# A change to a kernel

A Trainium2 kernel in Tile for eight cores. Each change is traced through the code before it is run; then its result is given, and at the end why.

## The inputs

From the reference program:

~~~python
D_MODEL = 1024
BATCH = 1
SEQ = 1024
DEPTH = 1
D_MIX = D_MODEL
GDN_HEADS = 4
GDN_DK = 128
GDN_DV = 128
MLSTM_HEADS = 4
MLSTM_DK = 128
MLSTM_DV = 128
N_DIR = 2
CONV_K = 5
CHUNK = 64
PEER_HEADS = 8
PEER_NKEYS = 128
PEER_N = PEER_NKEYS * PEER_NKEYS
PEER_DKEY = 256
PEER_TOPK = 16
PEER_BLOCK = 128
EPS = 1e-6
GDN_QK = GDN_HEADS * GDN_DK
GDN_V = GDN_HEADS * GDN_DV
ML_QK = MLSTM_HEADS * MLSTM_DK
ML_V = MLSTM_HEADS * MLSTM_DV
SPLIT_SIZES = (GDN_QK, GDN_QK, GDN_V, GDN_V, N_DIR * GDN_HEADS, N_DIR * GDN_HEADS,
               ML_QK, ML_QK, ML_V, ML_V, N_DIR * MLSTM_HEADS, N_DIR * MLSTM_HEADS)
D_IN = sum(SPLIT_SIZES)
kernel_name = "hybrid_gdn_mlstm_peer_block"
_drawn_inputs = setup_float32
def setup_float32(seed: int = 0) -> dict:
    key = jax.random.key(0)
    ks = jax.random.split(key, 20)
    f32 = jnp.float32
    nrm = lambda k, shp, sc: jax.random.normal(k, shp, f32) * sc
    dt = jnp.exp(jax.random.uniform(ks[5], (DEPTH, N_DIR, GDN_HEADS), f32,
                                    np.log(1e-3).astype(np.float32), np.log(1e-1).astype(np.float32)))
    return {
        "x": nrm(ks[0], (BATCH, SEQ, D_MODEL), 1.0),
        "norm1_g": 1.0 + nrm(ks[1], (DEPTH, D_MODEL), 0.02),
        "w_in": nrm(ks[2], (DEPTH, D_MODEL, D_IN), D_MODEL ** -0.5),
        "conv_w": nrm(ks[3], (DEPTH, 2 * GDN_QK + GDN_V, CONV_K), CONV_K ** -0.5),
        "gdn_a_log": jnp.log(jax.random.uniform(ks[4], (DEPTH, N_DIR, GDN_HEADS), f32, 1.0, 16.0)),
        "gdn_dt_bias": jnp.log(jnp.expm1(dt)),
        "gdn_norm_g": 1.0 + nrm(ks[6], (DEPTH, GDN_DV), 0.02),
        "mlstm_i_bias": nrm(ks[7], (DEPTH, N_DIR, MLSTM_HEADS), 0.1),
        "mlstm_f_bias": jax.random.uniform(ks[8], (DEPTH, N_DIR, MLSTM_HEADS), f32, 3.0, 6.0),
        "mlstm_norm_g": 1.0 + nrm(ks[9], (DEPTH, ML_V), 0.02),
        "w_out": nrm(ks[10], (DEPTH, D_MIX, D_MODEL), D_MIX ** -0.5),
        "norm2_g": 1.0 + nrm(ks[11], (DEPTH, D_MODEL), 0.02),
        "peer_wq": nrm(ks[12], (DEPTH, D_MODEL, PEER_HEADS * PEER_DKEY), D_MODEL ** -0.5),
        "peer_keys": nrm(ks[13], (DEPTH, PEER_HEADS, 2, PEER_NKEYS, PEER_DKEY // 2), (PEER_DKEY // 2) ** -0.5),
        "peer_u": nrm(ks[14], (DEPTH, PEER_N, D_MODEL), D_MODEL ** -0.5),
        "peer_v": nrm(ks[15], (DEPTH, PEER_N, D_MODEL), PEER_HEADS ** -0.5),
        "normf_g": 1.0 + nrm(ks[16], (D_MODEL,), 0.02),
    }
def setup_float32(seed=0):
    import zlib
    import numpy as np
    out = dict(_drawn_inputs(seed))
    spreads = {}
    factors = {'gdn_norm_g': 35.623,
     'mlstm_i_bias': 7.752,
     'mlstm_norm_g': 41.871,
     'normf_g': 23.404,
     'norm2_g': 16.866}
    for name, (base, spread) in spreads.items():
        noise = np.random.default_rng([zlib.crc32(name.encode()), seed]).standard_normal(out[name].shape)
        drawn = base * np.exp(spread * noise) if base else spread * noise
        out[name] = __import__('jax').numpy.asarray(drawn.astype(out[name].dtype))
    for name, factor in factors.items():
        out[name] = (out[name] * factor).astype(out[name].dtype)
    return out
def setup_inputs():
    return {k: jnp.asarray(v).astype(jnp.bfloat16) for k, v in setup_float32(0).items()}
~~~

## The kernel

This version passes the check below. Parts that the changes do not touch are left out, as marked.

~~~python
import numpy as np
import concourse.bass as bass
import concourse.tile as tile
from concourse import mybir
from concourse.kernels.custom_comms.mesh import tile_mesh_allgather_device, tile_mesh_alltoall_device
dt = mybir.dt
F32, F16, BF, I32 = dt.float32, dt.float16, dt.bfloat16, dt.int32
ALU = mybir.AluOpType
ACT = mybir.ActivationFunctionType
AX = mybir.AxisListType
GROUPS = [list(range(8))]
ALL = ("core_a", "core_b", "hbm")
EPS = 1e-6
DBG = None
def input_shard_spec():
    return {"peer_u": (None, ALL, None), "peer_v": (None, ALL, None)}
def _consts():
# ... lines 18 to 36 left out
    core = np.zeros((8, 128, 16), np.float32)
    for pid in range(8):
        h, d = pid // 2, pid % 2
        core[pid, :, 0] = d
        core[pid, :, 1] = 1 - d
        core[pid, :, 2 + d * 4 + h] = 1
        for j in range(4):
            core[pid, 8 * j + d * 4 + h, 10 + j] = 1
# ... lines 45 to 49 left out
    return c16, c32, perm, core, ci
def kernel(tc, ins, outs):
    nc = tc.nc
    T, V, S, G, Y = nc.tensor, nc.vector, nc.scalar, nc.gpsimd, nc.sync
# ... lines 54 to 56 left out
    permd = nc.inline_tensor(permn, name="permd")
    cored = nc.inline_tensor(coren, name="cored")
    cid = nc.inline_tensor(cin, name="cid")
    pid = nc.partition_id()
    hh = pid // 2
    dd = pid % 2
    def bc(ap, n):
        return ap.unsqueeze(2).to_broadcast([ap.shape[0], ap.shape[1], n])
    def bcm(ap, n):
        return ap.unsqueeze(1).to_broadcast([ap.shape[0], n, ap.shape[1]])
    v8 = lambda ap: ap.rearrange("p (a b) -> p a b", a=8)
    def dbg(name, ap):
        if DBG is not None:
            DBG(nc, name, ap)
    win = ins["w_in"][0].rearrange("(k p) c -> p k c", p=128)
    x = ins["x"][0]
    cpool = tc.alloc_tile_pool(name="cst", bufs=1)
    c16 = cpool.tile([128, c16n.shape[1]], F16, name="c16")
    c32 = cpool.tile([128, 384], F32, name="c32")
    perm = cpool.tile([128, 128], F16, name="perm")
    core = cpool.tile([128, 16], F32, name="core")
    ci = cpool.tile([128, 178], I32, name="ci")
    id16, J16, m_bd, m_o16, m_o32, m_o64, m_sl, m_iu, iota = (c16[:, 128 * n : 128 * n + 128] for n in range(9))
    id32, tri32, one32 = (c32[:, 128 * n : 128 * n + 128] for n in range(3))
    eps = cpool.tile([128, 1], F32, name="eps")
# ... lines 82 to 88 stand in the diff
    UT = big.tile([128, 8, 2048], BF, name="UT")
    keysT = big.tile([128, 16, 128], BF, name="keysT", tag="kt")
    h2T = big.tile([128, 8, 128], F16, name="h2T", tag="h2T")
    S.preload_act_table_set("natural_log_exp_and_others")
# ... lines 93 to 104 stand in the diff
        Y.dma_start(out=xs[:, j, :], in_=x[bass.ds((dd * (7 - 2 * j) + j) * 128, 128), :])
    g1T = cpool.tile([128, 8], BF, name="g1T")
    OFF = [0, 512, 1024, 2064, 2576, 3088]
    Wraw = [pA.tile([128, 8, 128], BF, name=f"W{g}") for g in range(6)]
    Wg = [w[:].bitcast(F16) for w in Wraw]
    Wgt = pA.tile([128, 8, 32], BF, name="Wgt")
    def ldw(g):
        Y.dma_start(out=Wraw[g][:], in_=win[:, :, bass.ds(hh * 128 + OFF[g], 128)])
    for j in range(4):
        ldx(j)
    S.dma_start(out=g1T[:], in_=ins["norm1_g"][0].rearrange("(k p) -> p k", p=128), allow_slow_non_contiguous=True)
    S.dma_start(out=core[:], in_=cored[bass.ds(pid, 1), :, :].rearrange("a p f -> (a p) f"))
    Y.dma_start(out=Wgt[:, :, 0:16], in_=win[:, :, 2048:2064])
    Y.dma_start(out=Wgt[:, :, 16:32], in_=win[:, :, 4112:4128])
    for j in range(4, 8):
        ldx(j)
# ... lines 121 to 127 stand in the diff
    bia = pA.tile([128, 4, 8], BF, name="bia")
    for n, k in enumerate(["gdn_a_log", "gdn_dt_bias", "mlstm_i_bias", "mlstm_f_bias"]):
        Y.dma_start(out=bia[:, n, :], in_=ins[k][0].flatten().partition_broadcast(128))
    Y.dma_start(out=c32[:], in_=c32d[:, :])
    for g in (2, 3, 4, 5):
        ldw(g)
    xo = pA.tile([128, 1024], BF, name="xo")
    Y.dma_start(out=xo[:], in_=x[bass.ds(pid * 128, 128), :])
    Wz8 = big.tile([128, 8, 512], BF, name="Wz0", tag="sc")
    Y.dma_start(out=Wz8[:], in_=win[:, :, 1536:2048])
    Wz9 = [pA.tile([128, 4, 512], BF, name=f"Wz1{hf}", tag=f"z{hf}") for hf in range(2)]
    for hf in range(2):
        Y.dma_start(out=Wz9[hf][:], in_=win[:, hf * 4 : hf * 4 + 4, 3600:4112])
# ... lines 141 to 153 stand in the diff
        else:
            S.activation(out, t[:], ACT.Exp, scale=-0.5, bias=bias)
    xTa = pA.tile([128, 8, 1024], F16, name="xT", tag="y")
    def xT(k, sl):
# ... lines 158 to 180 stand in the diff
        V.scalar_tensor_tensor(weff[:, :, tp], cw[:, :, 4 - tp], core[:, 0:1], weff[:, :, tp], op0=ALU.mult, op1=ALU.add)
    dg = pA.tile([128, 3, 5, 128], F16, name="dg", tag="dg")
# ... lines 183 to 236 stand in the diff
    V.tensor_scalar(zg[:, :, 2], gx[:, :, 2], b4[:, 2:3], None, op0=ALU.add)
    V.tensor_scalar(zg[:, :, 3], gx[:, :, 3], b4[:, 3:4], -1.0, op0=ALU.add, op1=ALU.mult)
    sp = pA.tile([128, 8, 4], F32, name="sp")
    S.activation(sp[:], zg[:], ACT.Abs)
    S.activation(sp[:], sp[:], ACT.Exp, scale=-1.0)
    S.activation(sp[:], sp[:], ACT.Ln, bias=1.0)
    V.scalar_tensor_tensor(sp[:].rearrange("p a b -> p (a b)"), zg[:].rearrange("p a b -> p (a b)"), 0.0, sp[:].rearrange("p a b -> p (a b)"), op0=ALU.max, op1=ALU.add)
    ea = pA.tile([128, 1], F32, name="ea")
    S.activation(ea[:], b4[:, 0:1], ACT.Exp)
    gg = pA.tile([128, 8], F32, name="gg")
    V.tensor_scalar(gg[:], sp[:, :, 0], ea[:], -1.0, op0=ALU.mult, op1=ALU.mult)
    beta = pA.tile([128, 8], F32, name="beta")
# ... lines 249 to 256 stand in the diff
    T.matmul(pc[:, 16:24], lhsT=tri32, rhs=lf[:], start=True, stop=True)
    T.matmul(pc[:, 24:32], lhsT=one32, rhs=lf[:], start=True, stop=True)
# ... lines 259 to 283 stand in the diff
    S.activation(gt[:], gl, ACT.Exp)
    egl = pA.tile([128, 8], F32, name="egl")
    V.tensor_tensor(egl[:], gl, gcum, op=ALU.subtract)
# ... lines 287 to 294 stand in the diff
    for hf in range(2):
        h4 = slice(hf * 4, hf * 4 + 4)
        pk = P1()
        for b in range(4):
            sl = slice((hf * 4 + b) * 128, (hf * 4 + b) * 128 + 128)
            T.matmul(pk[:, b * 128 : b * 128 + 128], lhsT=kT[:, sl], rhs=kT[:, sl], start=True, stop=True)
        V.tensor_tensor(N[:, h4, :], v4(pk[:]), Dm[:, h4, :], op=ALU.mult)
        ptn = P16()
# ... lines 303 to 309 stand in the diff
        h4 = slice(hf * 4, hf * 4 + 4)
        V.tensor_tensor(Pa[:, h4, :], N[:, h4, :], bcm(m_bd, 4), op=ALU.mult)
        V.tensor_tensor(PaT[:, h4, :], NT[:, h4, :], bcm(m_bd, 4), op=ALU.mult)
        V.tensor_tensor(Tm[:, h4, :], Pa[:, h4, :], bcm(id16, 4), op=ALU.add)
        V.tensor_tensor(TT[:, h4, :], PaT[:, h4, :], bcm(id16, 4), op=ALU.add)
    for i, m in enumerate([m_o16, m_o32, m_o64]):
        G.tensor_tensor(No[i][:], NT[:], bcm(m, 8), op=ALU.mult)
    def mm4(hf, lhs, rhs, acc=None):
        p = P1()
        for b in range(4):
            o = p[:, b * 128 : b * 128 + 128]
            if acc is not None:
                T.matmul(o, lhsT=id16, rhs=acc[:, hf * 4 + b, :], start=True, stop=False)
            T.matmul(o, lhsT=lhs[:, hf * 4 + b, :], rhs=rhs[:, hf * 4 + b, :], start=acc is None, stop=True)
        return p[:].rearrange("p (a b) -> p a b", a=4)
    for lv in range(3):
        for hf in range(2):
            h4 = slice(hf * 4, hf * 4 + 4)
            a = mm4(hf, PaT, Pa)
            b_ = mm4(hf, Pa, PaT)
            V.tensor_copy(Pa[:, h4, :], a)
            S.copy(PaT[:, h4, :], b_)
        for hf in range(2):
            h4 = slice(hf * 4, hf * 4 + 4)
            a = mm4(hf, PaT, Tm)
            b_ = mm4(hf, Pa, TT, acc=TT)
            V.tensor_tensor(Tm[:, h4, :], a, Tm[:, h4, :], op=ALU.add)
            S.copy(TT[:, h4, :], b_)
    for lv in range(3):
        for hf in range(2):
            h4 = slice(hf * 4, hf * 4 + 4)
            a = mm4(hf, No[lv], Tm)
            (S.copy if hf else V.tensor_copy)(Z[:, h4, :], a)
        for hf in range(2):
            h4 = slice(hf * 4, hf * 4 + 4)
            if lv < 2:
                a = mm4(hf, TT, Z)
            b_ = mm4(hf, Z, TT, acc=TT)
            if lv < 2:
# ... lines 349 to 357 stand in the diff
    kbe = pA.tile([128, 8, 128], F16, name="kbe", tag="Pa")
    kd = pA.tile([128, 8, 128], F16, name="kd")
    vb = pA.tile([128, 8, 128], F16, name="vb", tag="NT")
    V.tensor_tensor(kbe[:], v8(ptk[:]), bc(nbe[:], 128), op=ALU.mult)
    V.tensor_tensor(kd[:], v8(ptk[:]), bc(egl[:], 128), op=ALU.mult)
    for hf in range(2):
        pq = P1()
        for b in range(4):
            sl = slice((hf * 4 + b) * 128, (hf * 4 + b) * 128 + 128)
            T.matmul(pq[:, b * 128 : b * 128 + 128], lhsT=kT[:, sl], rhs=qT[:, sl], start=True, stop=True)
        h4 = slice(hf * 4, hf * 4 + 4)
        V.tensor_tensor(QK[:, h4, :], v4(pq[:]), DT[:, h4, :], op=ALU.mult)
    ptv = P16()
    for b in range(8):
        T.transpose(ptv[:, b * 128 : b * 128 + 128], vT[:, b * 128 : b * 128 + 128], id16)
    V.tensor_tensor(vb[:], v8(ptv[:]), bc(beta[:], 128), op=ALU.mult)
    qd = qT
    V.tensor_tensor(qd[:], qT[:], Ebc[:], op=ALU.mult)
    nwT = pA.tile([128, 8, 128], F16, name="nwT", tag="Ebc")
    for hf in range(2):
        a = mm4(hf, kbe, TT)
        (S.copy if hf else V.tensor_copy)(nwT[:, hf * 4 : hf * 4 + 4, :], a)
    Y1 = pA.tile([128, 8, 256], F16, name="Y1")
    St = pA.tile([128, 128], F16, name="St")
    V.memset(St[:], 0.0)
    for b in range(8):
        pv = P1()
        T.matmul(pv[:, 0:128], lhsT=TT[:, b, :], rhs=vb[:, b, :], start=True, stop=False)
        T.matmul(pv[:, 0:128], lhsT=nwT[:, b, :], rhs=St[:], start=False, stop=True)
        vn = pw.tile([128, 128], F16, name="vn", tag="vn")
        V.tensor_copy(vn[:], pv[:, 0:128])
        if b < 7:
            pS = P1()
            T.matmul(pS[:, 0:128], lhsT=kd[:, b, :], rhs=vn[:], start=True, stop=True)
        po = P1()
        T.matmul(po[:, 0:128], lhsT=qd[:, b * 128 : b * 128 + 128], rhs=St[:], start=True, stop=False)
        T.matmul(po[:, 0:128], lhsT=QK[:, b, :], rhs=vn[:], start=False, stop=True)
# ... lines 395 to 463 stand in the diff
    for k in range(8):
        T.transpose(pt[:, k * 128 : k * 128 + 128], xon[:, k * 128 : k * 128 + 128], id16)
    hoT = pw.tile([128, 8, 128], F16, name="hoT", tag="xn")
    V.tensor_tensor(hoT[:], v8(pt[:]), bc(g1T[:], 128), op=ALU.mult)
    gz = pA.tile([128, 2, 4, 128], F16, name="gz")
    for n in range(2):
# ... lines 470 to 499 stand in the diff
    for m in range(8):
        wo.append(pA.tile([128, 1024], BF, name=f"wo{m}", tag=f"W{m}" if m < 6 else f"pp{m - 6}"))
        Y.dma_start(out=wo[m][:], in_=ins["w_out"][0][m * 128 : m * 128 + 128, :])
    wqA = pA.tile([128, 4, 2048], BF, name="wqA", tag="y")
    wqs = [wqA[:, k, :] for k in range(4)]
    for k in range(4):
        Y.dma_start(out=wqs[k], in_=ins["peer_wq"][0][k * 128 : k * 128 + 128, :])
    for k in range(4, 8):
        w = pA.tile([128, 2048], BF, name=f"wq{k}", tag=f"z{k - 4}" if k < 6 else "f4", bufs=4 if k > 5 else None)
        wqs.append(w[:])
        Y.dma_start(out=w[:], in_=ins["peer_wq"][0][k * 128 : k * 128 + 128, :])
# ... lines 511 to 544 stand in the diff
    rsqrt(s2[:, 3:4], s2[:, 2:3], 1.0 / 1024, "rt4")
    pt = P16()
    for n in range(2):
        ns = slice(n * 512, n * 512 + 512)
        V.scalar_tensor_tensor(h2[:, ns], x2[:, ns], s2[:, 3:4], g2b[:, ns], op0=ALU.mult, op1=ALU.mult)
        for k in range(n * 4, n * 4 + 4):
            T.transpose(pt[:, k * 128 : k * 128 + 128], h2[:, k * 128 : k * 128 + 128], id16)
        (S.copy if n else V.tensor_copy)(h2T[:, n * 4 : n * 4 + 4, :], v4(pt[:, ns]))
    h2all = big.tile([128, 8, 1024], F16, name="h2all", tag="hx")
    tile_mesh_allgather_device(tc, h2all[:], h2T[:].rearrange("p k t -> p (k t)"), "R P F -> S P R F", replica_groups=GROUPS)
    qy = [pA.tile([128, 4, 128], F16, name=f"qy{q}", tag=f"Pm{q}") for q in range(4)]
    for q in range(4):
        p = P1()
        for n in range(4):
            for k in range(8):
                T.matmul(p[:, n * 128 : n * 128 + 128], lhsT=wqs[k][:, (q * 4 + n) * 128 : (q * 4 + n) * 128 + 128], rhs=h2T[:, k, :], start=k == 0, stop=k == 7)
        S.copy(qy[q][:], p[:].rearrange("p (a b) -> p a b", a=4))
    sc = big.tile([128, 2048], F32, name="sc", tag="sc")
    for q in range(4):
        p = P1()
        for n in range(4):
            T.matmul(p[:, n * 128 : n * 128 + 128], lhsT=qy[q][:, n, :], rhs=keysT[:, q * 4 + n, :], start=True, stop=True)
        V.scalar_tensor_tensor(
            sc[:, q * 512 : q * 512 + 512].bitcast(I32).rearrange("p (a b) -> p a b", a=4), p[:].bitcast(I32).rearrange("p (a b) -> p a b", a=4), -128, bcm(ci[:, 0:128], 4), op0=ALU.bitwise_and, op1=ALU.bitwise_or
        )
    dbg("sc", sc[:])
    ps.release()
    pw.release()
    pA.release()
    pB = tc.alloc_tile_pool(name="pB", bufs=1)
    pv_ = tc.alloc_tile_pool(name="pv", bufs=3)
    ps = tc.alloc_tile_pool(name="ps2", bufs=2, space=bass.MemoryType.PSUM)
    act = pB.tile([128, 4, 8, 16, 32], F16, name="act")
    Vs = pB.tile([128, 16, 1024], BF, name="Vs")
    Y.dma_start(out=Vs[:], in_=ins["peer_v"][0].rearrange("(j p) d -> p j d", p=128))
    gfb = pB.tile([128, 1024], BF, name="gfb")
    S.dma_start(out=gfb[:], in_=ins["normf_g"][:].partition_broadcast(128))
    imat = big.tile([128, 128, 16], F16, name="imat", tag="kt")
    G.tensor_copy(imat[:], bc(iota, 16))
    St3 = big.tile([128, 8, 128], F16, name="St3", tag="h2T")
    G.memset(St3[:], 0.0)
    def uphase(j):
        p = ps.tile([128, 1024], F32, tag="u", name="pu", bufs=2)
        for n in range(2):
            for k in range(8):
                T.matmul(p[:, n * 512 : n * 512 + 512].rearrange("p (a b) -> p a b", a=4), lhsT=UT[:, k, j * 128 : j * 128 + 128], rhs=h2all[:, n * 4 : n * 4 + 4, k * 128 : k * 128 + 128], start=k == 0, stop=k == 7)
        S.activation(act[:, :, :, j, :].rearrange("p q r t -> p r q t"), p[:].rearrange("p (r q t) -> p r q t", r=8, q=4), ACT.Gelu)
    s16 = pB.tile([128, 16, 16], F32, name="s16")
    for g in range(16):
        src = sc[:, g * 128 : g * 128 + 128]
        V.max(out=s16[:, g, 0:8], in_=src)
        sc2 = pv_.tile([128, 128], F32, name="sc2", tag="sc2", bufs=2)
        V.match_replace(out=sc2[:], in_to_replace=s16[:, g, 0:8], in_values=src, imm_value=-3.0e38)
        V.max(out=s16[:, g, 8:16], in_=sc2[:])
# ... lines 599 to 605 left out
    for a in range(8):
        nj = 16 // (a + 1)
        V.tensor_tensor(CB[:, :, off : off + nj], sv[:, :, 0, a : a + 1].to_broadcast([128, 8, nj]), sv[:, :, 1, 0:nj], op=ALU.add)
        off += nj
    V.tensor_tensor(CB[:, :, 42:50], sv[:, :, 0, 8:16], sv[:, :, 1, 0:1].to_broadcast([128, 8, 8]), op=ALU.add)
    CBi = CB[:].bitcast(I32)
    V.scalar_tensor_tensor(CBi, CBi, -256, bcm(ci[:, 128:178], 8), op0=ALU.bitwise_and, op1=ALU.bitwise_or)
    best = pB.tile([128, 8, 16], F32, name="best")
    for h in range(8):
        V.max(out=best[:, h, 0:8], in_=CB[:, h, :])
        cb2 = pv_.tile([128, 50], F32, name="cb2", tag="cb2")
        V.match_replace(out=cb2[:], in_to_replace=best[:, h, 0:8], in_values=CB[:, h, :], imm_value=-3.0e38)
        V.max(out=best[:, h, 8:16], in_=cb2[:])
# ... lines 619 to 621 left out
    V.tensor_tensor(gate, best[:], best[:, :, 0:1].to_broadcast([128, 8, 16]), op=ALU.subtract)
    S.activation(gate, gate, ACT.Exp)
    zs = pB.tile([128, 8], F32, name="zs")
    V.reduce_sum(zs[:], gate, axis=AX.X)
    V.reciprocal(zs[:], zs[:])
    V.tensor_tensor(gate, gate, bc(zs[:], 16), op=ALU.mult)
# ... lines 628 to 632 left out
    for q in range(2):
        for hf in range(2):
            E = V if q == 0 else G
            eq = pB.tile([128, 64, 16], F16, name=f"eq{q}", tag="eq")
            V.tensor_tensor(eq[:], bc(cF[:, q, hf * 64 : hf * 64 + 64], 16), bcm(iota[:, 0:16], 64), op=ALU.is_equal)
            e4 = eq[:].rearrange("p (h k) i -> p h k i", h=4)
            E.tensor_tensor(e4, e4, idf[:, hf * 4 : hf * 4 + 4, q, :].unsqueeze(2).to_broadcast([128, 4, 16, 16]), op=ALU.mult)
            V.reduce_sum(IJ[:, q, hf * 64 : hf * 64 + 64], eq[:], axis=AX.X)
    dbg("IJ", IJ[:])
    IJT = pB.tile([128, 3, 128], F16, name="IJT")
    Gs, Gr = {}, {}
    def ijt():
        ptj = ps.tile([128, 512], F32, tag="g", name="pg", bufs=4)
        for q in range(3):
            T.transpose(ptj[:, q * 128 : q * 128 + 128], IJ[:, q, :], id32)
        V.tensor_copy(IJT[:].rearrange("p a b -> p (a b)"), ptj[:, 0:384])
    def gbatch(m):
        q, hf = m // 2, m % 2
        tsl = slice(m * 16, m * 16 + 16)
        if hf == 0:
            Gs[q] = pv_.tile([128, 128, 32], F16, name="Gs", tag="Gs", bufs=2)
        A = pv_.tile([128, 128, 16], F16, name="A", tag="A", bufs=2)
        B = pv_.tile([128, 128, 16], F16, name="B", tag="B", bufs=2)
        V.tensor_tensor(A[:], imat[:], bcm(IJT[:, 0, tsl], 128), op=ALU.is_equal)
        V.tensor_tensor(A[:], A[:], bcm(IJT[:, 2, tsl], 128), op=ALU.mult)
        V.tensor_tensor(B[:], imat[:], bcm(IJT[:, 1, tsl], 128), op=ALU.is_equal)
        for t4 in range(4):
            pgt = ps.tile([128, 512], F32, tag="g", name="pg", bufs=4)
            for tt in range(4):
                T.matmul(pgt[:, tt * 128 : tt * 128 + 128], lhsT=B[:, :, t4 * 4 + tt], rhs=A[:, :, t4 * 4 + tt], start=True, stop=True)
            o = hf * 16 + t4 * 4
            (V.tensor_copy if t4 == 3 else S.copy)(Gs[q][:, :, o : o + 4].rearrange("p i t -> p t i"), pgt[:].rearrange("p (t i) -> p t i", t=4))
        if hf == 1:
            Gr[q] = pB.tile([128, 8, 512], F16, name="Gr", tag="gr", bufs=3)
# ... lines 667 to 671 left out
    def vphase(q, fill):
        Pp = pv_.tile([128, 8, 8, 32], F16, name="Pp", tag="Gs", bufs=2)
        for c in range(8):
            p = ps.tile([128, 512], F32, tag="g", name="pvv", bufs=4)
            for i in range(16):
                T.matmul(p[:, 0:256].rearrange("p (r t) -> p r t", r=8), lhsT=Vs[:, i, c * 128 : c * 128 + 128], rhs=act[:, q, :, i, :], start=i == 0, stop=i == 15)
            (S.copy if c % 2 else V.tensor_copy)(Pp[:, :, c, :], p[:, 0:256].rearrange("p (r t) -> p r t", r=8))
            fill(c)
        Pr[q] = pB.tile([128, 8, 256], F16, name="Pr", tag="gr", bufs=3)
        tile_mesh_alltoall_device(tc, Pr[q][:], Pp[:].rearrange("p s c t -> p s (c t)"), replica_groups=GROUPS)
    s3 = pB.tile([128, 4], F32, name="s3")
    of = pB.tile([128, 1024], BF, name="of")
    oall = big.tile([128, 8, 1024], BF, name="oall", tag="hx")
    outv = outs[0][0].rearrange("(r p) f -> p r f", p=128)
    def tail(q):
        sl = slice(q * 32, q * 32 + 32)
        p = ps.tile([128, 512], F32, tag="g", name="psm", bufs=4)
        for r in range(8):
            T.matmul(p[:, 0:256], lhsT=id16, rhs=Pr[q][:, r, :], start=r == 0, stop=r == 7)
        V.tensor_copy(St3[:, :, sl], p[:, 0:256].rearrange("p (c t) -> p c t", c=8))
        po = ps.tile([128, 1024], F32, tag="u", name="pfin", bufs=2)
        for c in range(8):
            T.matmul(po[:, c * 128 : c * 128 + 128], lhsT=St3[:, c, :], rhs=id16, start=True, stop=True)
        V.tensor_tensor(x2[sl, :], x2[sl, :], po[sl, :], op=ALU.add)
        S.activation(of[sl, :], x2[sl, :], ACT.Square, accum_out=s3[sl, 0:1])
        S.activation(s3[sl, 1:2], s3[sl, 0:1], ACT.Ln, scale=1.0 / 1024, bias=eps[sl, :])
        S.activation(s3[sl, 2:3], s3[sl, 1:2], ACT.Exp, scale=-0.5)
        V.scalar_tensor_tensor(of[sl, :], x2[sl, :], s3[sl, 2:3], gfb[sl, :], op0=ALU.mult, op1=ALU.mult)
        tile_mesh_allgather_device(tc, oall[sl, :, :], of[sl, :], "R P F -> S P R F", replica_groups=GROUPS)
        Y.dma_start(out=outv[sl, :, :], in_=oall[sl, :, :])
# ... lines 702 to 715 left out
    ps.release()
    pv_.release()
    pB.release()
    big.release()
    cpool.release()
~~~

## The check

Each version is built for the chip and then run in the instruction-level simulator with its race detector on. The run must end, and the outputs must be finite and agree with the reference within bounds. A version can fail by a data race, a semaphore race, a deadlock, NaN or inf, wrong values, a read of memory that it has not written, or a refusal by the build. The simulator fills memory that was never written with NaN and refuses most reads of bytes that still belong to an earlier tile. Tile gives a tile its slot at its first write; tiles of one tag take their slots in the order in which the code first writes them, while other ready work may be reordered; a deadlock over slots is found when the kernel is built.

## Change 1, to the kernel above

~~~diff
--- before.py
+++ after.py
@@ -82,7 +82,6 @@
     V.memset(eps[:], EPS)
     onesb = cpool.tile([128, 128], BF, name="onesb")
     V.memset(onesb[:], 1.0)
-    idb = cpool.tile([128, 128], BF, name="idb")
     lnq = cpool.tile([128, 1], F32, name="lnq")
     V.memset(lnq[:], float(-0.5 * np.log(128.0)))
     big = tc.alloc_tile_pool(name="big", bufs=1)
@@ -93,12 +92,12 @@
     pA = tc.alloc_tile_pool(name="pA", bufs=1)
     pw = tc.alloc_tile_pool(name="pw", bufs=2)
     ps = tc.alloc_tile_pool(name="ps", bufs=2, space=bass.MemoryType.PSUM)
-    def P2():
-        return ps.tile([128, 1024], F32, tag="b2", name="b2", bufs=2)
     def P1():
-        return ps.tile([128, 512], F32, tag="b1", name="b1", bufs=4)
+        return ps.tile([128, 512], F32, tag="b1", name="b1", bufs=8)
     def P16():
-        return ps.tile([128, 1024], F16, tag="b1", name="b1h", bufs=4)
+        return ps.tile([128, 1024], F16, tag="b1", name="b1h", bufs=8)
+    v4 = lambda ap: ap.rearrange("p (a b) -> p a b", a=4)
+    HS = [slice(0, 512), slice(512, 1024)]
     Y.dma_start(out=perm[:], in_=permd[bass.ds(dd, 1), :, :].rearrange("a p f -> (a p) f"))
     xs = big.tile([128, 8, 1024], BF, name="xs", tag="hx")
     def ldx(j):
@@ -121,7 +120,6 @@
     ldw(1)
     ldw(0)
     Y.dma_start(out=c16[:], in_=c16d[:, :])
-    G.tensor_copy(idb[:], id16)
     cw = pA.tile([128, 3, 5], BF, name="cw")
     for g in range(3):
         Y.dma_start(out=cw[:, g, :], in_=ins["conv_w"][0][bass.ds(hh * 128 + 512 * g, 128), :])
@@ -141,13 +139,14 @@
     ngb = pA.tile([128, 640], BF, name="ngb")
     Y.dma_start(out=ngb[:, 0:128], in_=ins["gdn_norm_g"][0].partition_broadcast(128))
     Y.dma_start(out=ngb[:, 128:640], in_=ins["mlstm_norm_g"][0].partition_broadcast(128))
-    keys = big.tile([128, 16, 128], BF, name="keys", tag="x2")
-    Y.dma_start(out=keys[:], in_=ins["peer_keys"][0].rearrange("h q k d -> k (h q) d"))
     Y.dma_start(out=ci[:], in_=cid[:, :])
+    Y.dma_start_transpose(out=keysT[:].rearrange("p a b -> p (a b)").unsqueeze(1), in_=ins["peer_keys"][0].rearrange("h q k d -> (h q k) d"))
+    for j in range(4):
+        Y.dma_start_transpose(out=UT[:, :, j * 512 : j * 512 + 512], in_=ins["peer_u"][0][j * 512 : j * 512 + 512, :])
     ss = pA.tile([128, 9], F32, name="ss")
     rs = pA.tile([128, 9], F32, name="rs")
     def rsqrt(out, in_, scale, tmpname, bias=None):
-        t = pA.tile(list(in_.shape), F32, name=tmpname, tag="f4", bufs=4) if in_.shape[1] > 16 else pw.tile(list(in_.shape), F32, name=tmpname, tag=tmpname)
+        t = pw.tile(list(in_.shape), F32, name=tmpname, tag=tmpname)
         S.activation(t[:], in_, ACT.Ln, bias=eps[:], scale=scale)
         if bias is None:
             S.activation(out, t[:], ACT.Exp, scale=-0.5)
@@ -158,23 +157,21 @@
         return xTa[:, k, sl]
     Wg32 = pA.tile([128, 8, 32], F16, name="Wg32")
     G.tensor_tensor(Wg32[:], Wgt[:], bc(g1T[:], 32), op=ALU.mult)
+    pgt = P1()
+    for g in (1, 0, 2, 3, 4, 5):
+        G.tensor_tensor(Wg[g], Wraw[g][:], bc(g1T[:], 128), op=ALU.mult)
     for j in range(8):
+        jk = pw.tile([128, 1024], BF, name="jk", tag="jk")
         xn = pw.tile([128, 1024], F16, name="xn", tag="xn")
-        S.activation(xn[:].bitcast(BF), xs[:, j, :], ACT.Square, accum_out=ss[:, j : j + 1])
+        S.activation(jk[:], xs[:, j, :], ACT.Square, accum_out=ss[:, j : j + 1])
         rsqrt(rs[:, j : j + 1], ss[:, j : j + 1], 1.0 / 1024, "rt1")
         V.tensor_scalar(xn[:], xs[:, j, :], rs[:, j : j + 1], None, op0=ALU.mult)
         pt = P16()
         for k in range(8):
             T.transpose(pt[:, k * 128 : k * 128 + 128], xn[:, k * 128 : k * 128 + 128], perm[:])
-        (S.copy if j % 4 == 3 else V.tensor_copy)(xTa[:, :, j * 128 : j * 128 + 128], v8(pt[:]))
-    for g in (1, 0, 2, 3, 4, 5):
-        G.tensor_tensor(Wg[g], Wraw[g][:], bc(g1T[:], 128), op=ALU.mult)
-    pg = P2()
-    for k in range(8):
-        for n in range(2):
-            T.matmul(pg[0:32, n * 512 : n * 512 + 512], lhsT=Wg32[:, k, :], rhs=xT(k, slice(n * 512, n * 512 + 512)), start=k == 0, stop=k == 7)
-    gr = pA.tile([32, 1024], F32, name="gr", tag="f4", bufs=4)
-    S.copy(gr[:], pg[0:32, :])
+        V.tensor_copy(xTa[:, :, j * 128 : j * 128 + 128], v8(pt[:]))
+        for k in range(8):
+            T.matmul(pgt[:, j * 32 : j * 32 + 32], lhsT=xT(k, slice(j * 128, j * 128 + 128)), rhs=Wg32[:, k, :], start=k == 0, stop=k == 7)
     weff = pA.tile([128, 3, 5], F32, name="weff")
     V.tensor_scalar(weff[:], cw[:], core[:, 1:2], None, op0=ALU.mult)
     for tp in range(5):
@@ -183,54 +180,52 @@
     def taps(g):
         for tp in range(5):
             V.tensor_scalar(dg[:, g, tp, :], id16, weff[:, g, tp : tp + 1], None, op0=ALU.mult)
-    def proj(g):
-        p = P2()
+    def proj(g, n):
+        p = P1()
         for k in range(8):
-            for n in range(2):
-                T.matmul(p[:, n * 512 : n * 512 + 512], lhsT=Wg[g][:, k, :], rhs=xT(k, slice(n * 512, n * 512 + 512)), start=k == 0, stop=k == 7)
+            T.matmul(p[:], lhsT=Wg[g][:, k, :], rhs=xT(k, HS[n]), start=k == 0, stop=k == 7)
         return p
-    def conv(g, p):
+    def convsilu(g):
         pp = pA.tile([128, 1028], F16, name=f"pp{g}", tag=f"pp{g % 2}")
         G.memset(pp[:, 0:2], 0.0)
         G.memset(pp[:, 1026:1028], 0.0)
-        S.copy(pp[:, 2:514], p[:, 0:512])
-        V.tensor_copy(pp[:, 514:1026], p[:, 512:1024])
-        pcv = P2()
         for n in range(2):
+            p = proj(g, n)
+            (V.tensor_copy if n else S.copy)(pp[:, 2 + n * 512 : 514 + n * 512], p[:])
+        c = pA.tile([128, 1024], F16, name=f"cv{g}")
+        for n in range(2):
+            p = P1()
             for tp in range(5):
-                T.matmul(pcv[:, n * 512 : n * 512 + 512], lhsT=dg[:, g, tp, :], rhs=pp[:, tp + n * 512 : tp + n * 512 + 512], start=tp == 0, stop=tp == 4)
-        c = pA.tile([128, 1024], F16, name=f"cv{g}")
-        S.activation(c[:], pcv[:], ACT.Silu)
+                T.matmul(p[:], lhsT=dg[:, g, tp, :], rhs=pp[:, tp + n * 512 : tp + n * 512 + 512], start=tp == 0, stop=tp == 4)
+            e = pw.tile([128, 512], F32, name="se", tag="se")
+            S.activation(e[:], p[:], ACT.Exp, scale=-1.0)
+            S.activation(e[:], e[:], ACT.Ln, bias=1.0)
+            S.activation(e[:], e[:], ACT.Exp, scale=-1.0)
+            V.tensor_tensor(c[:, HS[n]], p[:], e[:], op=ALU.mult)
         return c
-    def l2n(g, c):
-        sq = pw.tile([128, 1024], BF, name="sq", tag="xn")
-        V.tensor_tensor(sq[:], c[:], c[:], op=ALU.mult)
-        rn = pA.tile([128, 1024], F32, name="rn", tag="f4", bufs=4)
-        for n in range(2):
-            hs = slice(n * 512, n * 512 + 512)
-            pn = P1()
-            T.matmul(pn[:], lhsT=onesb[:], rhs=sq[:, hs], start=True, stop=True)
-            S.activation(rn[:, hs], pn[:], ACT.Ln, bias=eps[:])
-            if g:
-                S.activation(rn[:, hs], rn[:, hs], ACT.Exp, scale=-0.5)
-            else:
-                S.activation(rn[:, hs], rn[:, hs], ACT.Exp, scale=-0.5, bias=lnq[:])
-            V.tensor_tensor(c[:, hs], c[:, hs], rn[:, hs], op=ALU.mult)
+    def l2n(g, c, n):
+        hs = HS[n]
+        sq = pw.tile([128, 512], BF, name="sq", tag="sq")
+        V.tensor_tensor(sq[:], c[:, hs], c[:, hs], op=ALU.mult)
+        rn = pw.tile([128, 512], F32, name="rn", tag="rn")
+        pn = P1()
+        T.matmul(pn[:], lhsT=onesb[:], rhs=sq[:], start=True, stop=True)
+        S.activation(rn[:], pn[:], ACT.Ln, bias=eps[:])
+        if g:
+            S.activation(rn[:], rn[:], ACT.Exp, scale=-0.5)
+        else:
+            S.activation(rn[:], rn[:], ACT.Exp, scale=-0.5, bias=lnq[:])
+        V.tensor_tensor(c[:, hs], c[:, hs], rn[:], op=ALU.mult)
     taps(1)
-    p = proj(1)
-    kT = conv(1, p)
-    taps(0)
-    p = proj(0)
-    qT = conv(0, p)
+    kT = convsilu(1)
     bsel = pA.tile([128, 4, 8], F32, name="bsel")
     V.tensor_tensor(bsel[:], bia[:], bcm(core[:, 2:10], 4), op=ALU.mult)
     b4 = pA.tile([128, 4], F32, name="b4")
     V.reduce_sum(b4[:], bsel[:], axis=AX.X)
-    pgt = P1()
-    for b in range(8):
-        T.matmul(pgt[:, b * 4 : b * 4 + 4], lhsT=gr[:, b * 128 : b * 128 + 128], rhs=core[0:32, 10:14], start=True, stop=True)
+    gsl = pA.tile([128, 32, 8], F32, name="gsl")
+    V.tensor_tensor(gsl[:], pgt[:, 0:256].rearrange("p (a b) -> p a b", b=8), bcm(core[:, 2:10], 32), op=ALU.mult)
     gx = pA.tile([128, 8, 4], F32, name="gx")
-    V.tensor_copy(gx[:].rearrange("p a b -> p (a b)"), pgt[:, 0:32])
+    V.reduce_sum(gx[:].rearrange("p a b -> p (a b)"), gsl[:], axis=AX.X)
     zg = pA.tile([128, 8, 4], F32, name="zg")
     V.tensor_scalar(zg[:, :, 0], gx[:, :, 0], b4[:, 1:2], None, op0=ALU.add)
     V.tensor_scalar(zg[:, :, 1], gx[:, :, 1], -1.0, None, op0=ALU.mult)
@@ -249,8 +244,6 @@
     S.activation(beta[:], sp[:, :, 1], ACT.Exp, scale=-1.0)
     lf = pA.tile([128, 8], F32, name="lf")
     V.tensor_scalar(lf[:], sp[:, :, 3], -1.0, None, op0=ALU.mult)
-    ggb = pA.tile([128, 8, 128], F32, name="ggb", tag="f4", bufs=4)
-    G.tensor_copy(ggb[:], bc(gg[:], 128))
     pc = P1()
     T.matmul(pc[:, 0:8], lhsT=tri32, rhs=gg[:], start=True, stop=True)
     T.matmul(pc[:, 8:16], lhsT=one32, rhs=gg[:], start=True, stop=True)
@@ -259,25 +252,27 @@
     cs = pA.tile([128, 32], F32, name="cs")
     V.tensor_copy(cs[:], pc[:, 0:32])
     gcum, gl = cs[:, 0:8], cs[:, 8:16]
-    pgb = P2()
-    for b in range(8):
-        T.matmul(pgb[:, b * 128 : b * 128 + 128], lhsT=ggb[:, b, :], rhs=tri32, start=True, stop=True)
-    dif = pA.tile([128, 8, 128], F32, name="dif", tag="f4", bufs=4)
-    V.tensor_tensor(dif[:], v8(pgb[:]), bc(gcum, 128), op=ALU.subtract)
+    nbeta = pA.tile([128, 8], F32, name="nbeta")
+    V.tensor_scalar(nbeta[:], beta[:], -1.0, None, op0=ALU.mult)
     Ebc = pA.tile([128, 1024], F16, name="Ebc")
-    S.activation(Ebc[:], pgb[:], ACT.Exp)
-    dmn = pA.tile([128, 8, 128], F32, name="dmn", tag="f4", bufs=4)
-    V.tensor_scalar(dmn[:], dif[:], 0.0, None, op0=ALU.min)
-    V.tensor_scalar(dif[:], dif[:], 0.0, None, op0=ALU.max)
     DT = pA.tile([128, 8, 128], F16, name="DT")
     Dm = pA.tile([128, 8, 128], F16, name="Dm")
-    nbeta = pA.tile([128, 8], F32, name="nbeta")
-    V.tensor_scalar(nbeta[:], beta[:], -1.0, None, op0=ALU.mult)
-    S.activation(Dm[:], dif[:], ACT.Exp, scale=-1.0)
-    V.tensor_tensor(Dm[:], Dm[:], bcm(m_sl, 8), op=ALU.mult)
-    G.tensor_tensor(Dm[:], Dm[:], bc(nbeta[:], 128), op=ALU.mult)
-    S.activation(DT[:], dmn[:], ACT.Exp)
-    V.tensor_tensor(DT[:], DT[:], bcm(m_iu, 8), op=ALU.mult)
+    for n in range(2):
+        h4 = slice(n * 4, n * 4 + 4)
+        pgb = P1()
+        for b in range(4):
+            T.matmul(pgb[:, b * 128 : b * 128 + 128], lhsT=gg[:, n * 4 + b : n * 4 + b + 1].to_broadcast([128, 128]), rhs=tri32, start=True, stop=True)
+        dif = pw.tile([128, 4, 128], F32, name="dif", tag="dif")
+        V.tensor_tensor(dif[:], v4(pgb[:]), bc(gcum[:, h4], 128), op=ALU.subtract)
+        S.activation(Ebc[:, HS[n]], pgb[:], ACT.Exp)
+        dmn = pw.tile([128, 4, 128], F32, name="dmn", tag="dmn")
+        V.tensor_scalar(dmn[:], dif[:], 0.0, None, op0=ALU.min)
+        V.tensor_scalar(dif[:], dif[:], 0.0, None, op0=ALU.max)
+        S.activation(Dm[:, h4, :], dif[:], ACT.Exp, scale=-1.0)
+        V.tensor_tensor(Dm[:, h4, :], Dm[:, h4, :], bcm(m_sl, 4), op=ALU.mult)
+        G.tensor_tensor(Dm[:, h4, :], Dm[:, h4, :], bc(nbeta[:, h4], 128), op=ALU.mult)
+        S.activation(DT[:, h4, :], dmn[:], ACT.Exp)
+        G.tensor_tensor(DT[:, h4, :], DT[:, h4, :], bcm(m_iu, 4), op=ALU.mult)
     eg = pA.tile([128, 8], F32, name="eg")
     S.activation(eg[:], gcum, ACT.Exp)
     gt = pA.tile([128, 8], F32, name="gt")
@@ -287,8 +282,8 @@
     S.activation(egl[:], egl[:], ACT.Exp)
     nbe = pA.tile([128, 8], F32, name="nbe")
     V.tensor_tensor(nbe[:], nbeta[:], eg[:], op=ALU.mult)
-    l2n(1, kT)
-    v4 = lambda ap: ap.rearrange("p (a b) -> p a b", a=4)
+    l2n(1, kT, 0)
+    l2n(1, kT, 1)
     N = Dm
     NT = pA.tile([128, 8, 128], F16, name="NT")
     QK = DT
@@ -303,7 +298,6 @@
         for b in range(4):
             T.transpose(ptn[:, b * 128 : b * 128 + 128], N[:, hf * 4 + b, :], id16)
         S.copy(NT[:, h4, :], v4(ptn[:, 0:512]))
-    l2n(0, qT)
     Tm, TT, Pa, PaT, Z = (pA.tile([128, 8, 128], F16, name=n) for n in ("Tm", "TT", "Pa", "PaT", "Z"))
     No = [pA.tile([128, 8, 128], F16, name=f"No{i}") for i in range(3)]
     for hf in range(2):
@@ -349,9 +343,12 @@
                 V.tensor_tensor(Tm[:, h4, :], a, Tm[:, h4, :], op=ALU.add)
             S.copy(TT[:, h4, :], b_)
     dbg("TT", TT[:])
+    taps(0)
+    qT = convsilu(0)
+    l2n(0, qT, 0)
+    l2n(0, qT, 1)
     taps(2)
-    p = proj(2)
-    vT = conv(2, p)
+    vT = convsilu(2)
     ptk = P16()
     for b in range(8):
         T.transpose(ptk[:, b * 128 : b * 128 + 128], kT[:, b * 128 : b * 128 + 128], id16)
@@ -395,69 +392,9 @@
         if b < 7:
             V.scalar_tensor_tensor(St[:], St[:], gt[:, b : b + 1], pS[:, 0:128], op0=ALU.mult, op1=ALU.add)
         S.copy(Y1[:, bass.ds(dd * (7 - 2 * b) + b, 1), 0:128], po[:, 0:128].unsqueeze(1))
-    mq = pA.tile([128, 1024], F16, name="mq")
-    mk = pA.tile([128, 1024], F16, name="mk")
-    p = proj(3)
-    V.tensor_copy(mq[:], p[:])
-    p = proj(4)
-    S.mul(mk[:], p[:], 128.0**-0.5)
-    pre = pA.tile([128, 9], F32, name="pre")
-    V.memset(pre[:], 0.0)
-    V.tensor_tensor_scan(pre[:, 1:9], cs[:, 24:32], cs[:, 24:32], 0.0, op0=ALU.add, op1=ALU.bypass)
-    Fc = pA.tile([128, 8], F32, name="Fc")
-    V.tensor_tensor(Fc[:], cs[:, 16:24], pre[:, 0:8], op=ALU.add)
-    av = pA.tile([128, 8], F32, name="av")
-    V.tensor_tensor(av[:], zg[:, :, 2], Fc[:], op=ALU.subtract)
-    par = P2()
-    for b in range(8):
-        T.matmul(par[0:1, b * 128 : b * 128 + 128], lhsT=av[:, b : b + 1], rhs=id32, start=True, stop=True)
-    arow = pA.tile([1, 1024], F32, name="arow", tag="f4", bufs=4)
-    V.tensor_copy(arow[:], par[0:1, :])
-    Mrow = pA.tile([1, 1024], F32, name="Mrow", tag="f4", bufs=4)
-    V.tensor_tensor_scan(Mrow[:], arow[:], arow[:], 0.0, op0=ALU.max, op1=ALU.max)
-    pMb = P2()
-    for n in range(2):
-        T.matmul(pMb[:, n * 512 : n * 512 + 512], lhsT=one32[0:1, :], rhs=Mrow[:, n * 512 : n * 512 + 512], start=True, stop=True)
-    Mb = pA.tile([128, 1024], F32, name="Mb")
-    S.copy(Mb[:], pMb[:])
-    pMc = P1()
-    for b in range(8):
-        T.matmul(pMc[:, b : b + 1], lhsT=Mrow[:, b * 128 : b * 128 + 128], rhs=one32[0:1, 0:1], start=True, stop=True)
-    enm = pA.tile([128, 8], F32, name="enm")
-    V.tensor_tensor(enm[:], Fc[:], pMc[:, 0:8], op=ALU.add)
-    S.activation(enm[:], enm[:], ACT.Exp, scale=-1.0)
-    va = pA.tile([128, 8, 129], F16, name="va")
-    V.memset(va[:, :, 128:129], 1.0)
-    p = P2()
-    for b in range(8):
-        for k in range(8):
-            T.matmul(p[:, b * 128 : b * 128 + 128], lhsT=xT(k, slice(b * 128, b * 128 + 128)), rhs=Wg[5][:, k, :], start=k == 0, stop=k == 7)
-    V.tensor_copy(va[:, :, 0:128], v8(p[:]))
-    Pm = []
-    for j in range(8):
-        w = (8 - j) * 128
-        E = pw.tile([128, 1024], F16, name="E", tag="E")
-        S.activation(E[:, 0:w], Mb[:, j * 128 :], ACT.Exp, scale=-1.0, bias=av[:, j : j + 1])
-        G.affine_select(E[:, 0:128], E[:, 0:128], pattern=[[1, 128]], compare_op=ALU.is_ge, fill=0.0, base=0, channel_multiplier=-1)
-        pj = pA.tile([128, w], F16, name=f"Pm{j}")
-        pq = P2()
-        for c0 in range(0, w, 512):
-            cw_ = min(512, w - c0)
-            T.matmul(pq[:, c0 : c0 + cw_], lhsT=mk[:, j * 128 : j * 128 + 128], rhs=mq[:, j * 128 + c0 : j * 128 + c0 + cw_], start=True, stop=True)
-        V.tensor_tensor(pj[:], pq[:, 0:w], E[:, 0:w], op=ALU.mult)
-        Pm.append(pj)
-    for b in range(8):
-        po = P1()
-        for j in range(b + 1):
-            T.matmul(po[:, 0:129], lhsT=Pm[j][:, (b - j) * 128 : (b - j) * 128 + 128], rhs=va[:, j, :], start=j == 0, stop=j == b)
-        dn = pw.tile([128, 1], F32, name="dn", tag="dn")
-        S.activation(dn[:], po[:, 128:129], ACT.Abs)
-        V.tensor_tensor(dn[:], dn[:], enm[:, b : b + 1], op=ALU.max)
-        V.reciprocal(dn[:], dn[:])
-        S.activation(Y1[:, bass.ds(dd * (7 - 2 * b) + b, 1), 128:256], po[:, 0:128].unsqueeze(1), ACT.Copy, scale=dn[:])
-    dbg("Y1", Y1[:])
     xon = pw.tile([128, 1024], F16, name="xn", tag="xn")
-    S.activation(xon[:].bitcast(BF), xo[:], ACT.Square, accum_out=ss[:, 8:9])
+    jk = pw.tile([128, 1024], BF, name="jk", tag="jk")
+    S.activation(jk[:], xo[:], ACT.Square, accum_out=ss[:, 8:9])
     rsqrt(rs[:, 8:9], ss[:, 8:9], 1.0 / 1024, "rt1")
     V.tensor_scalar(xon[:], xo[:], rs[:, 8:9], None, op0=ALU.mult)
     pt = P16()
@@ -470,30 +407,80 @@
         p = P1()
         for k in range(8):
             T.matmul(p[:], lhsT=hoT[:, k, :], rhs=Wz8[:, k, :] if n == 0 else Wz9[k // 4][:, k % 4, :], start=k == 0, stop=k == 7)
-        t = pw.tile([128, 512], F32, name="gzt", tag="xn")
+        t = pw.tile([128, 512], F32, name="gzt", tag="se")
         gv = gz[:, n, :, :]
-        tv = t[:].rearrange("p (a b) -> p a b", a=4)
+        S.activation(t[:], p[:], ACT.Exp, scale=-1.0)
+        S.activation(t[:], t[:], ACT.Ln, bias=1.0)
+        S.activation(t[:], t[:], ACT.Exp, scale=-1.0)
         if n == 0:
-            S.activation(t[:], p[:], ACT.Silu)
-            V.tensor_tensor(gv, tv, bcm(ngb[:, 0:128], 4), op=ALU.mult)
+            V.tensor_tensor(t[:], p[:], t[:], op=ALU.mult)
+            V.tensor_tensor(gv, v4(t[:]), bcm(ngb[:, 0:128], 4), op=ALU.mult)
         else:
-            S.activation(t[:], p[:], ACT.Tanh, scale=0.5)
-            V.tensor_scalar(t[:], t[:], 0.5, 0.5, op0=ALU.mult, op1=ALU.add)
-            V.tensor_tensor(gv, tv, ngb[:, 128:640].rearrange("p (a b) -> p a b", a=4), op=ALU.mult)
+            V.tensor_tensor(gv, v4(t[:]), v4(ngb[:, 128:640]), op=ALU.mult)
     dbg("gz", gz[:])
-    for q in range(2):
-        pt = P16().bitcast(BF)
-        for n in range(8):
-            T.transpose(pt[:, n * 128 : n * 128 + 128], keys[:, q * 8 + n, :], idb[:])
-        V.tensor_copy(keysT[:, q * 8 : q * 8 + 8, :], v8(pt[:]))
-    u = ins["peer_u"][0].rearrange("(j p) d -> p j d", p=128)
-    for j in range(16):
-        ut = pw.tile([128, 1024], BF, name="ut", tag="ut", bufs=2)
-        Y.dma_start(out=ut[:], in_=u[:, j, :])
-        pt = P16().bitcast(BF)
-        for k in range(8):
-            T.transpose(pt[:, k * 128 : k * 128 + 128], ut[:, k * 128 : k * 128 + 128], idb[:])
-        (S.copy if j % 2 else V.tensor_copy)(UT[:, :, j * 128 : j * 128 + 128], v8(pt[:]))
+    mq = pA.tile([128, 1024], F16, name="mq")
+    mk = pA.tile([128, 1024], F16, name="mk")
+    for n in range(2):
+        p = proj(3, n)
+        V.tensor_copy(mq[:, HS[n]], p[:])
+        p = proj(4, n)
+        S.mul(mk[:, HS[n]], p[:], 128.0**-0.5)
+    pre = pA.tile([128, 9], F32, name="pre")
+    V.memset(pre[:], 0.0)
+    V.tensor_tensor_scan(pre[:, 1:9], cs[:, 24:32], cs[:, 24:32], 0.0, op0=ALU.add, op1=ALU.bypass)
+    Fc = pA.tile([128, 8], F32, name="Fc")
+    V.tensor_tensor(Fc[:], cs[:, 16:24], pre[:, 0:8], op=ALU.add)
+    av = pA.tile([128, 8], F32, name="av")
+    V.tensor_tensor(av[:], zg[:, :, 2], Fc[:], op=ALU.subtract)
+    arow = pA.tile([1, 1024], F32, name="arow", tag="f4", bufs=2)
+    Mrow = pA.tile([1, 1024], F32, name="Mrow", tag="f4", bufs=2)
+    Mb = pA.tile([128, 1024], F32, name="Mb")
+    for n in range(2):
+        par = P1()
+        for b in range(4):
+            T.matmul(par[0:1, b * 128 : b * 128 + 128], lhsT=av[:, n * 4 + b : n * 4 + b + 1], rhs=id32, start=True, stop=True)
+        V.tensor_copy(arow[:, HS[n]], par[0:1, :])
+        V.tensor_tensor_scan(Mrow[:, HS[n]], arow[:, HS[n]], arow[:, HS[n]], Mrow[:, 511:512] if n else 0.0, op0=ALU.max, op1=ALU.max)
+        pMb = P1()
+        T.matmul(pMb[:], lhsT=one32[0:1, :], rhs=Mrow[:, HS[n]], start=True, stop=True)
+        S.copy(Mb[:, HS[n]], pMb[:])
+    pMc = P1()
+    for b in range(8):
+        T.matmul(pMc[:, b : b + 1], lhsT=Mrow[:, b * 128 : b * 128 + 128], rhs=one32[0:1, 0:1], start=True, stop=True)
+    enm = pA.tile([128, 8], F32, name="enm")
+    V.tensor_tensor(enm[:], Fc[:], pMc[:, 0:8], op=ALU.add)
+    S.activation(enm[:], enm[:], ACT.Exp, scale=-1.0)
+    va = pA.tile([128, 8, 129], F16, name="va")
+    V.memset(va[:, :, 128:129], 1.0)
+    for n in range(2):
+        p = P1()
+        for b in range(4):
+            for k in range(8):
+                T.matmul(p[:, b * 128 : b * 128 + 128], lhsT=xT(k, slice((n * 4 + b) * 128, (n * 4 + b) * 128 + 128)), rhs=Wg[5][:, k, :], start=k == 0, stop=k == 7)
+        V.tensor_copy(va[:, n * 4 : n * 4 + 4, 0:128], v4(p[:]))
+    Pm = []
+    for j in range(8):
+        w = (8 - j) * 128
+        E = pw.tile([128, 1024], F16, name="E", tag="E")
+        S.activation(E[:, 0:w], Mb[:, j * 128 :], ACT.Exp, scale=-1.0, bias=av[:, j : j + 1])
+        G.affine_select(E[:, 0:128], E[:, 0:128], pattern=[[1, 128]], compare_op=ALU.is_ge, fill=0.0, base=0, channel_multiplier=-1)
+        pj = pA.tile([128, w], F16, name=f"Pm{j}")
+        for c0 in range(0, w, 512):
+            cw_ = min(512, w - c0)
+            pq = P1()
+            T.matmul(pq[:, 0:cw_], lhsT=mk[:, j * 128 : j * 128 + 128], rhs=mq[:, j * 128 + c0 : j * 128 + c0 + cw_], start=True, stop=True)
+            V.tensor_tensor(pj[:, c0 : c0 + cw_], pq[:, 0:cw_], E[:, c0 : c0 + cw_], op=ALU.mult)
+        Pm.append(pj)
+    for b in range(8):
+        po = P1()
+        for j in range(b + 1):
+            T.matmul(po[:, 0:129], lhsT=Pm[j][:, (b - j) * 128 : (b - j) * 128 + 128], rhs=va[:, j, :], start=j == 0, stop=j == b)
+        dn = pw.tile([128, 1], F32, name="dn", tag="dn")
+        S.activation(dn[:], po[:, 128:129], ACT.Abs)
+        V.tensor_tensor(dn[:], dn[:], enm[:, b : b + 1], op=ALU.max)
+        V.reciprocal(dn[:], dn[:])
+        S.activation(Y1[:, bass.ds(dd * (7 - 2 * b) + b, 1), 128:256], po[:, 0:128].unsqueeze(1), ACT.Copy, scale=dn[:])
+    dbg("Y1", Y1[:])
     g2b = pA.tile([128, 1024], BF, name="g2b", tag="dg")
     Y.dma_start(out=g2b[:], in_=ins["norm2_g"][0].partition_broadcast(128))
     wo = []
@@ -511,34 +498,34 @@
     R1 = pA.tile([128, 8, 256], F16, name="R1", tag="Mb")
     tile_mesh_alltoall_device(tc, R1[:], Y1[:], replica_groups=GROUPS)
     R1v = R1[:].rearrange("p (h d) f -> p h d f", d=2)
-    py = P2()
+    yss = pA.tile([128, 8], F32, name="yss")
+    yr = pA.tile([128, 8], F32, name="yr")
+    y16 = pA.tile([128, 8, 128], F16, name="y16", tag="No0")
+    yT = pA.tile([128, 8, 128], F16, name="yT", tag="No1")
     for n in range(2):
-        T.matmul(py[:, n * 512 : n * 512 + 512], lhsT=id16, rhs=R1v[:, 2 * n : 2 * n + 2, 0, :], start=True, stop=False)
-        T.matmul(py[:, n * 512 : n * 512 + 512], lhsT=J16, rhs=R1v[:, 2 * n : 2 * n + 2, 1, :], start=False, stop=True)
-    ysq = pA.tile([128, 1024], F32, name="ysq", tag="f4", bufs=4)
-    S.activation(ysq[:], py[:], ACT.Square)
-    yss = pA.tile([128, 8], F32, name="yss")
-    V.reduce_sum(yss[:], v8(ysq[:]), axis=AX.X)
-    yr = pA.tile([128, 8], F32, name="yr")
-    rsqrt(yr[:], yss[:], 1.0 / 128, "rt3")
-    y16 = pA.tile([128, 8, 128], F16, name="y16", tag="No0")
-    pt = P16()
-    for m in range(8):
-        V.scalar_tensor_tensor(y16[:, m, :], py[:, m * 128 : m * 128 + 128], yr[:, m : m + 1], gz[:, m % 2, m // 2, :], op0=ALU.mult, op1=ALU.mult)
-        T.transpose(pt[:, m * 128 : m * 128 + 128], y16[:, m, :], id16)
-    dbg("y16", y16[:])
-    yT = pA.tile([128, 8, 128], F16, name="yT", tag="No1")
-    for hf in range(2):
-        (S.copy if hf else V.tensor_copy)(yT[:, hf * 4 : hf * 4 + 4, :], v4(pt[:, hf * 512 : hf * 512 + 512]))
+        py = P1()
+        T.matmul(py[:], lhsT=id16, rhs=R1v[:, 2 * n : 2 * n + 2, 0, :], start=True, stop=False)
+        T.matmul(py[:], lhsT=J16, rhs=R1v[:, 2 * n : 2 * n + 2, 1, :], start=False, stop=True)
+        ysq = pw.tile([128, 512], F32, name="ysq", tag="dif")
+        S.activation(ysq[:], py[:], ACT.Square)
+        h4 = slice(n * 4, n * 4 + 4)
+        V.reduce_sum(yss[:, h4], v4(ysq[:]), axis=AX.X)
+        rsqrt(yr[:, h4], yss[:, h4], 1.0 / 128, "rt3")
+        pt = P16()
+        for a in range(4):
+            m = n * 4 + a
+            V.scalar_tensor_tensor(y16[:, m, :], py[:, a * 128 : a * 128 + 128], yr[:, m : m + 1], gz[:, m % 2, m // 2, :], op0=ALU.mult, op1=ALU.mult)
+            T.transpose(pt[:, a * 128 : a * 128 + 128], y16[:, m, :], id16)
+        S.copy(yT[:, h4, :], v4(pt[:, 0:512]))
     x2 = big.tile([128, 1024], F32, name="x2", tag="x2")
-    px = P2()
     s2 = pA.tile([128, 4], F32, name="s2")
     h2 = pA.tile([128, 1024], F16, name="h2", tag="No2")
     for n in range(2):
-        ns = slice(n * 512, n * 512 + 512)
+        ns = HS[n]
+        px = P1()
         for m in range(8):
-            T.matmul(px[:, ns], lhsT=yT[:, m, :], rhs=wo[(m % 2) * 4 + m // 2][:, ns], start=m == 0, stop=m == 7)
-        V.tensor_tensor(x2[:, ns], px[:, ns], xo[:, ns], op=ALU.add)
+            T.matmul(px[:], lhsT=yT[:, m, :], rhs=wo[(m % 2) * 4 + m // 2][:, ns], start=m == 0, stop=m == 7)
+        V.tensor_tensor(x2[:, ns], px[:], xo[:, ns], op=ALU.add)
         S.activation(h2[:, ns].bitcast(BF), x2[:, ns], ACT.Square, accum_out=s2[:, n : n + 1])
     dbg("x2", x2[:])
     V.tensor_tensor(s2[:, 2:3], s2[:, 0:1], s2[:, 1:2], op=ALU.add)
~~~

### Trace

1. Hunks in order.
 - `idb` goes from `cpool`.
 - `P2` goes; `P1` and `P16` share tag `b1` with bufs=8; `v4` moves up, and `HS` is new.
 - The `idb` copy and the `keys` load go. `keysT` and `UT` are filled by `dma_start_transpose` on `Y`. `rsqrt` always uses `pw`.
 - The norm loop gains `jk`, and gate projections accumulate into `pgt`; `gr` goes.
 - `proj`, `convsilu` and `l2n` work by halves with new `pw` tags `se`, `sq`, `rn`. `gsl` is new.
 - The decay matrices use `pw` tags `dif` and `dmn`; `ggb` goes.
 - `qT` is built after the inversion.
 - The mLSTM block moves behind `gz`; `arow` and `Mrow` use `f4` with bufs=2. The TensorE transposes of keys and u, and the `ut` tag, go.
 - `py` and `px` become single banks, and `ysq` takes tag `dif`.

2. PSUM space. `[128, 512]` F32 is 2048 B and `[128, 1024]` F16 is 2048 B, so eight slots take all 8 banks. Before, 4 banks plus 2 × 2 banks gave 8. Every new matmul output is at most 512 columns. The fit is exact.

3. Do the `pgt` groups clear each other? Group j=0 writes columns 0:32 with k=0..7, j=3 writes 96:128, and j=7 writes 224:256. `start=k == 0` clears bits but not data over the bank, and each group has closed before the next starts in TensorE order. The finished sums survive. The column is j*32 + c, and c runs over the 16 GDN and 16 mLSTM gate columns.

4. Gate selection. `pgt[:, 0:256]` viewed with b=8 gives 32 groups, row a = j*4 + gatekind. `bcm(core[:, 2:10], 32)` holds the one-hot at d*4+h. The old selector was row 8*jj + d*4 + h, the same pick. The sum lands in `gx[128, 8, 4]` as (block, kind), as before. Only one operand is in PSUM.

5. Can `pgt` starve the slots? It holds one bank from its first write until `gsl`. The reader needs only `pgt` and `core`, and seven other slots serve the transposes and projections. In the scan loop `po`, `pS`, `pv` need three. No cycle shows.

6. Transposes. For keys, the rows of (h q k) give row (hq)*128+k and the output is `[128, 1, 2048]`, so keysT[d, hq, k] is what the score matmul reads. For u, j=0 covers rows 0:512 and j=3 covers 1536:2048, and the target `UT[:, :, j*512:...]` puts feature k*128+p at (p, k). The dtype is BF, the destination is SBUF, and rows are multiples of 16. All of them issue from SP, so they are one stream of transposes. The Trainium skill (DMA: Bandwidth & Descriptors) warns only about two streams, and about transposes beside remote writes. Tile serializes them against remote sends on the same core. An arriving write from a faster core stays a weak question that the printed lines cannot settle.

7. Values. Silu becomes p·exp(−ln(1+exp(−p))). The projected values are of order 1, since `norm1_g` and `w_in` carry no large factor, so exp(−p) does not overflow. The n=1 sigmoid is the same chain. `Mrow` half 1 starts from `Mrow[:, 511:512]`, written by half 0. In the decay loop, lhsT broadcasts column n*4+b of `gg`, which equals the old `ggb` copy. `qT` is written before `pq` and `qd` read it.

8. Tag `f4`. `arow` and `Mrow` ask for bufs=2, while the unchanged wq line still gives `"f4", bufs=4 if k > 5 else None` for tiles of 4096 B. The builder's treatment of the mismatch is not shown. The space is therefore formed both ways.

9. SBUF before the change, bytes per partition, small tiles rounded to 32.
 - `cpool`: c16 2304 at least, c32 1536, perm 256, core 64, ci 736, onesb 256, idb 256, and small ones 96, giving 5504.
 - `big`: UT 32768, kt 4096, h2T 2048, hx 16384, sc 8192, x2 4096, giving 67584.
 - `pA`: W0-5 12288, xo 2048, z0/z1 8192, ngb 1280, y 16384, Wgt and Wg32 1024, dg 3840, pp 4160, cv 6144, Ebc/DT/Dm 6144, NT 2048, Tm..Z 10240, No 6144, kd 2048, Y1 4096, St 256, gz 2048, mq/mk 4096, Mb 4096, va 2080, Pm 256·36 = 9216, f4 4·4096 = 16384, and smalls about 1500. This gives about 125760.
 - `pw` twice each: xn 4096, ut 4096, E 4096, vn 512, and smalls about 200, giving about 13000.
 - Total: 5504 + 67584 + 125760 + 13000 = about 211850.
 - The Trainium skill (SBUF) gives 224 KiB active less a 16 KiB descriptor scratch, about 208 KiB. The old version fits by roughly 1 KB.

10. The second phase, as a test of that limit: `act` 32768, `Vs` 32768, `gr` 24576, `Gs` 16384, A and B 16384, smalls about 16400, plus `big` and `cpool`, come to about 212400. That too sits just under about 212,800, which agrees with about 208 KiB as the budget.

11. The change in the first phase. Added in `pw`, two slots each: jk 4096, se 4096, sq 2·1024 = 2048, rn 4096, dif 4096, dmn 4096, in all 22528. Added in `pA`: gsl 32·8·4 = 1024. Removed: ut 4096, idb 256. `f4` drops by 8192 if two slots count, or by 0 if four do. Net growth is 23552 − 4352 − 8192 = 11008, or 19200 with four slots. `keys` shared the `x2` tag, so its removal frees nothing. `gr`, `ggb`, old `dif`, `dmn`, `rn` and `ysq` all lived in `f4`, already counted.

12. New total: about 211850 + 11008 = 222860 B, against about 212,800. The excess is near 10 KB, well outside rounding of the small tiles. With four `f4` slots it is about 231050, above even the 229376 B physically present. `pA` and `pw` are open together with `big` and `cpool` until after the scores, so the pools do not overlay one another.

13. Weighing. The dataflow traced in steps 3 to 7 holds. The space overflow occurs at build time on every schedule, ahead of any run, and the `f4` bufs mismatch is a second possible refusal by the builder. The cross-core transpose question ranks last. The forecast is a refusal for lack of SBUF space. The remaining doubt is whether the allocator's real limit lies above 208 KiB.

Verdict before the run: the build refuses it (chance of passing: 22 in 100).

### Result

The version was refused by the build.

~~~text
AssertionError: In a pool, same tags must have the same bufs, align_bytes and offset, but bufs 4 != 2 or align_bytes 32 != 32 or offset None != None for f4
~~~

## Why change 1 failed

Another version passed the same check. Against the failing version (the hunks that bear on the fault; 4 others are left out):

~~~diff
--- before.py
+++ after.py
@@ -492,10 +492,10 @@
     for k in range(4):
         Y.dma_start(out=wqs[k], in_=ins["peer_wq"][0][k * 128 : k * 128 + 128, :])
     for k in range(4, 8):
-        w = pA.tile([128, 2048], BF, name=f"wq{k}", tag=f"z{k - 4}" if k < 6 else "f4", bufs=4 if k > 5 else None)
+        w = pA.tile([128, 2048], BF, name=f"wq{k}", tag=f"z{k - 4}" if k < 6 else "f4", bufs=2 if k > 5 else None)
         wqs.append(w[:])
         Y.dma_start(out=w[:], in_=ins["peer_wq"][0][k * 128 : k * 128 + 128, :])
-    R1 = pA.tile([128, 8, 256], F16, name="R1", tag="Mb")
+    R1 = big.tile([128, 8, 256], F16, name="R1", tag="x2")
     tile_mesh_alltoall_device(tc, R1[:], Y1[:], replica_groups=GROUPS)
     R1v = R1[:].rearrange("p (h d) f -> p h d f", d=2)
     yss = pA.tile([128, 8], F32, name="yss")
~~~

The change rewrites `arow` and `Mrow` as `pA.tile([1, 1024], F32, ..., tag="f4", bufs=2)`. It leaves the `peer_wq` loop alone, where k = 6 and 7 still ask the same pool for `tag=f"z{k - 4}" if k < 6 else "f4", bufs=4 if k > 5 else None`. The builder's rule, stated by the message, is that tiles of one tag in one pool must agree in bufs. `f4` is first requested with 2 and then, at k = 6, with 4, which gives "bufs 4 != 2 ... for f4". The align values agree and both offsets are None, so bufs alone is refused.

In the passing kernel every printed `f4` request, the wq line included, carried `bufs=4`.

The repair's `bufs=2 if k > 5 else None` cures the mismatch: four names (`arow`, `Mrow`, wq6, wq7) then share two slots. The other printed line that differs moves `R1` from the tag `Mb` of `pA` to the `x2` tag of `big`; it has no part in this message, and four hunks are not printed. That space would also have run out is likely from the trace's sum, but not run.

On a chip. The build refuses this version, so no program exists and nothing reaches a chip.

The trace in hindsight. The forecast was right, but by a wrong leading cause: step 13 put lack of SBUF space first. Step 8 held the real one, with both bufs values quoted, yet left it as "treatment of the mismatch is not shown" and ranked it "a second possible refusal".

Step 11's "`f4` drops by 8192 if two slots count, or by 0 if four do" is sound as arithmetic on slots of 4096 bytes, but the builder accepts neither reading while the two bufs values differ.

Steps 9 to 12 rested partly on left-out widths, such as `c16`, and on estimates like "smalls about 1500". The result settles the bufs rule; the space overflow stays open. The passing version has no mismatch, and its printed lines do not show how much space it saves in all. The transpose doubt in step 6 is unchanged by the repair, and the simulator pass does not settle it for the chip.

To carry over. When a change alters the bufs of a tag, list every tile of that tag in that pool, including those named through a conditional expression in unchanged lines, and check that all ask for the same bufs.
